# A change to a kernel

A Trainium2 kernel in raw Bass. Each change is traced through the code before it is run; then its result is given, and at the end why.

## The inputs

From the reference program:

~~~python
D_MODEL = 1024
BATCH = 1
SEQ = 1024
DEPTH = 1
DEC_BATCH = 8
DEC_SEQ = 4
PAST_LEN = 4096
PAGE_SIZE = 128
MLA_HEADS = 16
QK_NOPE = 64
QK_ROPE = 32
V_HEAD = 64
Q_LORA = 384
KV_LORA = 256
ROPE_THETA = 10000.0
Q_BLOCK = 128
ATTN_SCALE = (QK_NOPE + QK_ROPE) ** -0.5
SSM_EXPAND = 2
D_INNER = SSM_EXPAND * D_MODEL
SSM_HEADDIM = 64
SSM_HEADS = D_INNER // SSM_HEADDIM
SSM_GROUPS = 4
SSM_STATE = 128
CONV_WIDTH = 4
CONV_DIM = D_INNER + 2 * SSM_GROUPS * SSM_STATE
SSD_CHUNK = 256
D_FF = ((8 * D_MODEL // 3 + 255) // 256) * 256
ALPHA = (2.0 * DEPTH) ** 0.25
BETA = (8.0 * DEPTH) ** -0.25
IN_SPLITS = (Q_LORA, KV_LORA, QK_ROPE, D_INNER, CONV_DIM, SSM_HEADS, 2 * D_MODEL)
IN_OFFSETS = tuple(sum(IN_SPLITS[:i + 1]) for i in range(len(IN_SPLITS) - 1))
D_IN_PROJ = sum(IN_SPLITS)
kernel_name = "hybrid_mla_ssd_gated_deepnorm_step"
~~~

The reference program's inputs, by name, type and shape:

~~~text
x_prompt: float32 [1, 1024, 1024]
x_sample: float32 [8, 4, 1024]
cache_ckv: float32 [1, 320, 128, 256]
cache_kpe: float32 [1, 320, 128, 32]
state_ssm: float32 [1, 8, 32, 64, 128]
state_conv: float32 [1, 8, 3, 3072]
page_table: int32 [8, 32]
w_in: float32 [1, 1024, 7872]
b_gate: float32 [1, 2048]
q_norm_g: float32 [1, 384]
kv_norm_g: float32 [1, 256]
w_uq: float32 [1, 384, 1536]
w_ukv: float32 [1, 256, 2048]
conv_w: float32 [1, 4, 3072]
conv_b: float32 [1, 3072]
dt_bias: float32 [1, 32]
a_log: float32 [1, 32]
d_skip: float32 [1, 32]
ssm_norm_g: float32 [1, 2048]
w_branch_a: float32 [1, 1024, 1024]
w_branch_b: float32 [1, 2048, 1024]
w_out: float32 [1, 1024, 1024]
ln1_g: float32 [1, 1024]
ln1_b: float32 [1, 1024]
w_ffn_gate: float32 [1, 1024, 2816]
w_ffn_up: float32 [1, 1024, 2816]
w_ffn_down: float32 [1, 2816, 1024]
ln2_g: float32 [1, 1024]
ln2_b: float32 [1, 1024]
~~~

## The kernel

This version passes the check below. Parts that the changes do not touch are left out, as marked.

~~~python
from contextlib import ExitStack, contextmanager
import math
import numpy as np
import concourse.bass as bass
from concourse import mybir
F32 = mybir.dt.float32
F32R = mybir.dt.float32r
BF16 = mybir.dt.bfloat16
I32 = mybir.dt.int32
ALU = mybir.AluOpType
ACT = mybir.ActivationFunctionType
AX = mybir.AxisListType.X
P = 128
D_MODEL, SEQ, NB, NT = 1024, 1024, 8, 4
NS = NB * NT
TOK = SEQ + NS
CH = TOK // 3
HEADS, NOPE, ROPE, VH = 16, 64, 32, 64
QH = NOPE + ROPE
QL, KL = 384, 256
PAGE, PAST = 128, 4096
NPG = PAST // PAGE
DI, SH, SP_, SG, SN = 2048, 32, 64, 4, 128
# ... lines 24 to 26 left out
SCALE = QH ** -0.5
# ... lines 28 to 35 left out
class Tally:
    def __init__(self, sem):
        self.sem, self.n, self.loops = sem, 0, []
# ... lines 39 to 43 left out
    def adds(self, by):
        self.n += by
        return by
    def next(self, by=1):
        self.n += by
        return self.value()
    def same(self):
        return self.value()
    def held(self, by=1):
        self.n += by
        return self.value(by)
# ... lines 55 to 59 left out
def looped(eng, count, per):
    begun = {t: t.n for t in per}
    with eng.Fori(0, count) as i:
        for t, p in per.items():
            t.loops.append((i, p, t.n))
        yield i
    wrong = {t.sem.name: t.n - begun[t] for t, p in per.items() if t.n - begun[t] != p}
    assert not wrong, wrong
    for t, p in per.items():
        t.loops.pop()
        t.n += p * (count - 1)
# ... lines 71 to 84 left out
    same = (s[:, None] // NT == s[None, :] // NT)
# ... lines 86 to 111 left out
OUTS = {"y_prompt": (1, SEQ, D_MODEL), "y_sample": (NB, NT, D_MODEL), "ckv_prompt": (1, 1, SEQ, KL),
        "kpe_prompt": (1, 1, SEQ, ROPE), "ssm_prompt": (1, 1, SH, SP_, SN), "conv_prompt": (1, 1, CW - 1, CONV),
        "ckv_sample": (1, NB, NT, KL), "kpe_sample": (1, NB, NT, ROPE), "ssm_sample": (1, NB, SH, SP_, SN),
        "conv_sample": (1, NB, CW - 1, CONV)}
def build(nc, a, o, stop=99, debug=None):
    sems = {}
    taken = {"yt_full0": ("x_full0", 80), "yt_full1": ("x_full1", 64), "gt_full0": ("st_full", 48),
# ... lines 119 to 122 left out
             "f_hi": ("cw_ready", 2), "f_split": ("st_turned", 2), "bank_read0": ("vecs_ready", 2),
             "bank_read1": ("qn_hi", 3), "ssq_ready": ("sq_ready", 5), "ssq_used": ("sq_used", 5),
             "res_half": ("x_whole", 8), "res_free0": ("half_done", 8), "res_free1": ("key_turned", 1),
# ... lines 126 to 132 stand in the diff
        if name not in sems:
            sems[name] = nc.alloc_semaphore(name)
        return sems[name]
    credit = {f"{name}{b}": by for name, by in (("keys_stored", 32), ("q_stored", 16), ("k_stored", 16),
                                                ("v_stored", 16), ("v_free", 1), ("cv_free", 1),
                                                ("so_stored", 16), ("zo_stored", 16),
                                                ("y_out", 3), ("y_stored", 16), ("pre_read", 2),
# ... lines 140 to 146 stand in the diff
            self[name].n = taken[name][1] if name in taken else credit.get(name, 0)
            return self[name]
    def scratch(name, shape):
        if debug is not None and name in debug:
# ... lines 151 to 175 left out
    def const(name):
        at, n = where[name]
        return cst[:, at:at + n]
    ident, ones = const("ident"), const("ones")
    V_GATE, V_QN, V_KVN, V_SSM, V_L1G, V_L1B, V_L2G, V_L2B, V_END = 0, 16, 19, 21, 37, 45, 53, 61, 69
    ps = nc.alloc_psum_tensor("ps", [P, 8, 512], F32)
# ... lines 182 to 202 left out
    ar = Arena(floor)
# ... lines 204 to 207 left out
    ar = Arena(floor)
# ... lines 209 to 212 left out
    kn_hi, kn_lo = ar("kn_hi", [P, 2, TOK], F32R), ar("kn_lo", [P, 2, TOK], F32R)
# ... lines 214 to 222 left out
    ar = Arena(floor + 6 * 64 * (-(-TOK * 4 // 64)))
# ... lines 224 to 232 left out
    ar = Arena(floor)
# ... lines 234 to 236 left out
    ar = Arena(low)
# ... lines 238 to 240 left out
    dt_, da, acs, dte, cdb, sp_u, sp_z, sp_w, sp_p = (ar(n, [P, 9, SH]) for n in
        ("dt_", "da", "acs", "dte", "cdb", "sp_u", "sp_z", "sp_w", "sp_p"))
    cdp = ar("cdp", [P, DI // P, NB])
    HG = SH // SG
    LOADS = 4
# ... lines 246 to 250 left out
    s_g = [ar(f"s_g{b}", [P, HG, P]) for b in range(2)]
    s_e = [ar(f"s_e{b}", [P, HG, P]) for b in range(2)]
    s_xd = [ar(f"s_xd{b}", [P, HG, SP_]) for b in range(2)]
    s_xe = [ar(f"s_xe{b}", [P, HG, SP_]) for b in range(2)]
    s_bt = [ar(f"s_bt{b}", [P, P]) for b in range(2)]
    s_cb = [ar(f"s_cb{b}", [P, P]) for b in range(2)]
    s_y = [ar(f"s_y{b}", [P, 4, P]) for b in range(2)]
    state = ar("state", [P, HG, SP_])
# ... lines 259 to 263 left out
    ar = Arena(low)
    QG = NB * HEADS
    HT = HEADS * NT
    kvb = [ar("kvb0", [P, NPG, KL]), None]
# ... lines 268 to 272 left out
    qpb = ar("qpb", [ROPE, NB, HT])
    qlat = ar("qlat", [P, 2, NB, HT])
# ... lines 275 to 277 left out
    kts = ar("kts", [NS, KL])
    pgi, pgf = ar("pgi", [P, NB], I32), ar("pgf", [P, NB])
    pgx = ar("pgx", [P, NB], mybir.dt.uint32)
    oats = ar("oats", [P, HEADS // 2, NS])
# ... lines 282 to 289 stand in the diff
    qpcur = ar("qpcur", [ROPE, HT])
    at_g = ar.at
    kvb[1], kpb[1] = ar("kvb1", [P, NPG, KL]), ar("kpb1", [P, NPG, ROPE])
    ar = Arena(at_g)
# ... lines 294 to 303 left out
    ar = Arena(low)
# ... lines 305 to 311 left out
    ar = Arena(at_j)
# ... lines 313 to 324 left out
    def _(sp):
# ... lines 326 to 351 left out
        def small_unit():
            def part(j):
# ... lines 354 to 400 left out
        def step(c, g, n=P):
# ... lines 402 to 463 left out
        def load_tile(name, buffer, j, src):
            sp.wait_ge(sem(f"{name}_free{j % 2}"), k[f"{name}_free{j % 2}"].held())
# ... lines 466 to 499 left out
    def _(pool):
# ... lines 501 to 504 left out
        def split(u, s, first=False):
# ... lines 506 to 508 left out
            pool.tensor_tensor(whi[s][:, :], raw[:, u], ones[:, 0:1].broadcast_to([P, UNIT]), ALU.mult).then_inc(sem("unit_hi"), k["unit_hi"].adds(1))
            pool.wait_ge(sem("unit_hi"), k["unit_hi"].same())
            pool.tensor_tensor(wlo[s][:, :], raw[:, u], whi[s][:, :].bitcast(F32), ALU.subtract).then_inc(sem("unit_split"), k["unit_split"].adds(1))
# ... lines 512 to 514 left out
        def split_units(first, end):
            turns, rest = divmod(end - first, RAW)
            if turns:
                with looped(pool, turns, {k["unit_split"]: 4, k["unit_hi"]: 4, k["unit_done"]: 4} |
                            {k[f"raw_full{s}"]: 16 for s in range(RAW)}):
                    for u in range(first, first + RAW):
                        split(u % RAW, u % SPLIT)
            for u in range(end - rest, end):
                split(u % RAW, u % SPLIT)
# ... lines 524 to 535 stand in the diff
        def cached(b, col):
            if b == 1:
                pool.wait_ge(sem("prompt_over"), 1)
            for dst, src in ((kvb[b], a["cache_ckv"][0]), (kpb[b], a["cache_kpe"][0])):
                pool.indirect_dma_start(
                    out=dst[:, :, :].rearrange("p r c -> p (r c)"), out_offset=None,
                    in_=src.rearrange("n (j r) c -> (n j) (r c)", j=4),
                    in_offset=bass.IndirectOffsetOnAxis(ap=col, axis=0)).then_inc(sem(f"kv_full{b}"), k[f"kv_full{b}"].adds(16))
        for q in range(NB):
            if q >= 2:
                pool.wait_ge(sem("olat_read"), k["olat_read"].next())
# ... lines 547 to 550 left out
    def _(pe):
# ... lines 552 to 571 left out
        pe.wait_ge(sem("drow_wide"), 1)
        pe.transpose(ps[:, 6, 128:144], drow2[:, :], ident[0:16, 0:16]).then_inc(sem("vecs_turned"), 1)
        pe.wait_ge(sem("x_split"), k["x_split"].next(2))
        out_free = ["out_free"]
        def products(b, hi, lo, xh, xl, kt, chunks, m=P):
            n = 3 * kt
            for i in range(n):
                j, part = i // 3, i % 3
# ... lines 580 to 608 left out
            last.then_inc(sem("rot_ready"), k["rot_ready"].adds(1))
# ... lines 610 to 703 left out
        last = pe.matmul(ps[0:SH, 4, 0:NS], da[0:NS, 8, :], const("causal_s")[0:NS], start=True, stop=True)
# ... lines 705 to 707 left out
        for j in range(DI // P):
            last = pe.matmul(ps[:, 5, j * NS:(j + 1) * NS], spread[0:SH, j * P:(j + 1) * P], act_[:, SEQ:TOK],
# ... lines 710 to 712 left out
        def ssm_pre(b, l, n=P):
            pe.wait_ge(sem(f"step_full{l}"), k[f"step_full{l}"].next(64))
            pe.wait_ge(sem(f"pre_read{b}"), k[f"pre_read{b}"].held(2))
            for j in range(4):
                pe.transpose(ps[0:n, 2 * b, j * P:(j + 1) * P], s_x[l][:, j, 0:n], ident)
# ... lines 718 to 737 stand in the diff
                pe.matmul(ps[r:r + 64, 4, h // 2 * NS:(h // 2 + 1) * NS], s_xd[0][0:NS, h], s_g[0][0:NS, h, 0:NS],
                          start=h < 2, stop=False, skip_group_check=True)
            for q in range(NB + 1):
                if q < NB:
                    b = q % 2
                    pe.wait_ge(sem(f"si_full{q % LOADS}"), k[f"si_full{q % LOADS}"].next(16))
                    for j in range(4):
                        last = pe.transpose(ps[:, 2 + b, j * P:(j + 1) * P], s_in[q % LOADS][:, j], ident)
                    last.then_inc(sem(f"it_turned"), k[f"it_turned"].adds(1))
                if q:
                    b = (q - 1) % 2
                    pe.wait_ge(sem(f"it_ready{b}"), k[f"it_ready{b}"].next())
                    for h in range(HG):
                        r = 64 * (h % 2)
                        c = h // 2 * NS + (q - 1) * NT
                        last = pe.matmul(ps[r:r + 64, 4, c:c + NT], s_it[b][:, h // 2, r:r + 64], s_e[0][:, h, (q - 1) * NT:q * NT],
                                         start=False, stop=h == HG - 1, skip_group_check=True)
                    last.then_inc(sem("off_done"), k["off_done"].adds(1))
                    pe.wait_ge(sem("u_ready"), k["u_ready"].next())
                    pe.wait_ge(sem(f"new_out{b}"), k[f"new_out{b}"].held())
                    for j in range(4):
                        last = pe.matmul(ps[:, 6 + b, j * P:(j + 1) * P], s_u[b][:, j * P:(j + 1) * P], s_bt[0][0:NS, :],
# ... lines 760 to 767 stand in the diff
            ssm_pre(0, 0)
            for c in range(8):
                ssm_pre((c + 1) % 2, *(((c + 1) % LOADS,) if c < 7 else (LOADS, NS)))
                ssm_main(c % 2)
            pe.wait_ge(sem("state_ready"), k["state_ready"].next())
            for j in range(4):
                last = pe.transpose(ps[:, 7, j * P:(j + 1) * P], state[:, 2 * j:2 * j + 2].rearrange("p h q -> p (h q)"), ident)
            last.then_inc(sem("end_turned"), k["end_turned"].adds(1))
# ... lines 776 to 780 left out
        def scores(n):
# ... lines 782 to 784 left out
            pe.wait_ge(sem(f"s_read{n % 2}"), k[f"s_read{n % 2}"].held())
# ... lines 786 to 790 left out
            last = pe.matmul(ps[:, 2 * (n % 2) + at // 512, at % 512:at % 512 + P], ident_b[:, :], after_b[:, :], start=False, stop=True,
                             skip_group_check=True)
            last.then_inc(sem("s_ready"), k["s_ready"].adds(1))
        def turn_probs(n):
            q = n % NQ
            pe.wait_ge(sem(f"s_read{n % 2}"), k[f"s_read{n % 2}"].same())
            for part in range(1 + (q >= 4)):
                pe.wait_ge(sem(f"pt_read{part}"), k[f"pt_read{part}"].held())
                for j in range(part * 4, min(q + 1, part * 4 + 4)):
                    last = pe.transpose(ps[:, 4 + part, j % 4 * P:(j % 4 + 1) * P], pr[n % 2][:, j * P:(j + 1) * P], ident)
                last.then_inc(sem(f"t_ready{part}"), k[f"t_ready{part}"].adds(1))
        def weigh(n):
            b, q = n // NQ, n % NQ
            for part in range(1 + (q >= 4)):
                pe.wait_ge(sem(f"pt_read{part}"), k[f"pt_read{part}"].same())
            pe.wait_ge(sem(f"o_read{n % 2}"), k[f"o_read{n % 2}"].held())
# ... lines 807 to 809 left out
        def attention_pair(final):
# ... lines 811 to 821 left out
            for part in range(2):
                pe.wait_ge(sem(f"pt_read{part}"), k[f"pt_read{part}"].held())
                for j in range(4):
                    last = pe.transpose(ps[:, 4 + part, j * P:(j + 1) * P], ob[:, part * 4 + j, :], ident)
                last.then_inc(sem(f"t_ready{part}"), k[f"t_ready{part}"].adds(1))
# ... lines 827 to 847 left out
            for h in range(HEADS):
                last = pe.matmul(ps[:, j, h * NS:(h + 1) * NS], ukt[:, h, j * P:(j + 1) * P], qs[:, h, :], start=True, stop=True)
# ... lines 850 to 856 stand in the diff
                    pe.wait_ge(sem(f"gr_read{e}"), k[f"gr_read{e}"].held(2))
                    for j in range(2):
                        for r in range(2):
                            pe.transpose(ps[:, 4 + e, (2 * j + r) * P:(2 * j + r + 1) * P], kvb[b][:, gr * 2 + r, j * P:(j + 1) * P], ident)
                    for r in range(2):
# ... lines 862 to 868 stand in the diff
                    for r in range(2):
                        c = (gr - 1) * 2 + r
                        out = ps[:, c // 8, c % 8 * HT:(c % 8 + 1) * HT]
# ... lines 872 to 874 left out
            for i in range(2):
                pe.matmul(ps[0:NS, 6, 0:HT], kns[:, i, :], qcur[:, i], start=i == 0, stop=False)
            pe.matmul(ps[0:NS, 6, 0:HT], krs[:, :], qpcur[:, :], start=False, stop=True).then_inc(sem("scores_ready"), k["scores_ready"].adds(1))
            pe.wait_ge(sem("max_ready"), k["max_ready"].next())
# ... lines 879 to 899 stand in the diff
                last = pe.matmul(ps[r:r + 64, 0, h // 2 * NS:(h // 2 + 1) * NS], wkv[:, j, h * P + NOPE:(h + 1) * P], olat[:, j, h, :],
                                 start=j == 0, stop=j == 1)
# ... lines 902 to 980 left out
    def _(act):
# ... lines 982 to 1105 left out
            act.activation(s_e[b][:, :, 0:n], s_a[l][:, :, 0:n], ACT.Exp).then_inc(sem("e_ready"), k["e_ready"].adds(1))
            act.wait_ge(sem("pre_ready"), k["pre_ready"].next())
            act.activation(s_bt[b][0:n, :], ps[0:n, 2 * b + 1, 0:P], ACT.Copy).then_inc(sem(f"pre_read{b}"), k[f"pre_read{b}"].adds(1))
            act.wait_ge(sem("dm_ready"), k["dm_ready"].next())
            act.activation(s_g[b][0:n, :, 0:n], s_g[b][0:n, :, 0:n], ACT.Relu, scale=-1.0).then_inc(sem("relu_ready"), k["relu_ready"].adds(1))
            act.wait_ge(sem("relu_ready"), k["relu_ready"].same())
            act.activation(s_g[b][0:n, :, 0:n], s_g[b][0:n, :, 0:n], ACT.Exp, scale=-1.0).then_inc(sem("exp_ready"), k["exp_ready"].adds(1))
# ... lines 1113 to 1116 left out
        with looped(act, SG, {k[n]: 9 for n in ("relu_ready", "pre_ready", "e_ready", "dm_ready", "exp_ready")} |
# ... lines 1118 to 1125 left out
            act.wait_ge(sem("end_read"), k["end_read"].next())
            act.dma_start(o["ssm_prompt"][0, 0].rearrange("h p n -> (h p) n")[bass.ds(g * 512, 512), :]
                                             .rearrange("(j p) n -> p j n", p=P), stout[:, :, :]).then_inc(sem("st_stored"), k["st_stored"].adds(16))
            for q in range(NB + 1):
                if q < NB:
                    b = q % 2
                    act.wait_ge(sem("it_turned"), k["it_turned"].next())
                    if q >= 2:
                        act.wait_ge(sem("off_done"), k["off_done"].next())
                    act.activation(s_it[b][:, :, :], ps[:, 2 + b, :].rearrange("p (j n) -> p j n", n=P), ACT.Copy).then_inc(sem(f"it_ready{b}"), k[f"it_ready{b}"].adds(1))
                if q:
# ... lines 1137 to 1139 left out
                    act.dma_start(dst.rearrange("(j p) n -> p j n", p=P), s_new[(q - 1) % LOADS][:, :, :]).then_inc(sem(f"new_stored{(q - 1) % LOADS}"), k[f"new_stored{(q - 1) % LOADS}"].adds(16))
            act.wait_ge(sem("off_done"), k["off_done"].next(2))
            y_store(0, g, SEQ, NS)
        act.wait_ge(sem("st_stored"), k["st_stored"].same())
# ... lines 1144 to 1156 left out
        def attention_pair(i, final):
            for n in range(16):
                if n == 0:
                    act.wait_ge(sem("t_ready0"), k["t_ready0"].same())
                else:
                    act.wait_ge(sem("t_ready0"), k["t_ready0"].next())
# ... lines 1163 to 1170 left out
            act.wait_ge(sem("att_stored"), k["att_stored"].same())
# ... lines 1172 to 1174 left out
            act.dma_start(d_att[bass.ds(i * P, P), 0:SEQ], att[:, :]).then_inc(sem("att_stored"), k["att_stored"].adds(16))
# ... lines 1176 to 1180 left out
        act.wait_ge(sem("att_stored"), k["att_stored"].same())
# ... lines 1182 to 1188 left out
        for j in range(2):
            act.activation(qlat[:, j].rearrange("p b (h t) -> p b h t", t=NT),
                                               ps[:, j, :].rearrange("p (h b t) -> p b h t", h=HEADS, t=NT), ACT.Copy).then_inc(sem("qlat_ready"), k["qlat_ready"].adds(1))
        def sequence(b):
# ... lines 1193 to 1201 stand in the diff
        act.dma_start(d_att[:, SEQ:TOK].rearrange("(j p) n -> p j n", p=P), oats[:, :, :]).then_inc(sem("stored"), k["stored"].adds(16))
        act.wait_ge(sem("stored"), k["stored"].same())
# ... lines 1204 to 1206 left out
        def root(b, to, n):
            act.activation(thirds(to[:, :]), out3(b), ACT.Sqrt, bias=epsc[:, 1:2], scale=1.0 / n).then_inc(sem(f"res_free{b}"), k[f"res_free{b}"].adds(1))
        for g in range(4):
            act.wait_ge(sem("ssq_used"), k["ssq_used"].next(4))
            root(0, rsrow, DI // SG)
# ... lines 1212 to 1229 left out
        def layer_norm(g, b, split):
            act.wait_ge(sem("mean_ready"), k["mean_ready"].next())
            act.activation(thirds(murow[:, :]), out3(0), ACT.Copy, scale=1.0 / D_MODEL).then_inc(sem("res_free0"), k["res_free0"].adds(1))
# ... lines 1233 to 1239 left out
            for e in range(KT):
                act.wait_ge(sem("scaled"), k["scaled"].next())
                act.activation(mm[:, e], mm[:, e], ACT.Identity, bias=vecs[:, b + e:b + e + 1],
                                                     scale=vecs[:, g + e:g + e + 1]).then_inc(sem("affine_ready"), k["affine_ready"].adds(1))
# ... lines 1244 to 1277 left out
    def _(dve):
# ... lines 1279 to 1281 left out
                        drow[:, :].unsqueeze(2).broadcast_to([16, 2, 64])).then_inc(sem("drow_wide"), 1)
# ... lines 1283 to 1293 left out
        dve.wait_ge(sem("vecs_turned"), 1)
# ... lines 1295 to 1306 left out
            dve.reciprocal(rs[:, j0], rs[:, j0]).then_inc(sem("dve_step"), k["dve_step"].adds(1))
            dve.wait_ge(sem("dve_step"), k["dve_step"].same())
# ... lines 1309 to 1318 left out
            dve.wait_ge(sem("rot_ready"), k["rot_ready"].next())
            dve.tensor_tensor(thirds(rot[b][R0:R1]), ps[R0:R1, 3 * b:3 * b + 3, 0:CH],
                                                    thirds(rope_t[R0:R1, 1]), ALU.mult).then_inc(sem(f"out_free{b}"), k[f"out_free{b}"].adds(1))
            dve.tensor_tensor(rows_, rows_, rope_t[R0:R1, 0], ALU.mult).then_inc(sem("dve_step"), k["dve_step"].adds(1))
            dve.wait_ge(sem("dve_step"), k["dve_step"].same())
# ... lines 1324 to 1350 left out
            dve.memset(xraw[b][:, 0:CW - 1], 0.0).then_inc(sem("dve_step"), k["dve_step"].adds(1))
        dve.wait_ge(sem("cw_ready"), k["cw_ready"].same())
        dve.wait_ge(sem("dve_step"), k["dve_step"].same())
        for b in range(2):
            k[f"out_free{b}"].n += 8
        with looped(dve, NCONV // 2, {k["dve_step"]: 8, k["conv_a"]: 14} | {k[f"{n}{b}"]: 1 for b in range(2)
                                                             for n in ("out_free", "conv_done", "cv_free")}) as i:
            for b in range(2):
# ... lines 1359 to 1363 left out
                dve.tensor_copy(xs7[b][:, :, 0:3], cw[:, bass.ds(t, 1), 5:29].rearrange("p a (s t) -> p (a s) t", t=3)).then_inc(sem("dve_step"), k["dve_step"].adds(1))
                dve.tensor_copy(xs7[b][:, :, 3:7], xraw[b][:, 3 + SEQ:].rearrange("p (s t) -> p s t", t=NT)).then_inc(sem("dve_step"), k["dve_step"].adds(1))
                dve.tensor_copy(ccol[:, bass.ds(t, 1), 0:3].rearrange("p a b -> p (a b)"), xraw[b][:, SEQ:SEQ + 3]).then_inc(sem("dve_step"), k["dve_step"].adds(1))
                dve.tensor_scalar(cv[b][:, 0:SEQ], xraw[b][:, 0:SEQ], tap(0), tap(4), ALU.mult, ALU.add).then_inc(sem("conv_a"), 1)
                dve.wait_ge(sem("dve_step"), k["dve_step"].same())
                dve.tensor_copy(ccol[:, bass.ds(t, 1), 3:27].rearrange("p a (s t) -> p (a s) t", t=3), xs7[b][:, :, 4:7]).then_inc(sem("dve_step"), k["dve_step"].adds(1))
                dve.tensor_scalar(sample, xs7[b][:, :, 0:NT], tap(0), tap(4), ALU.mult, ALU.add).then_inc(sem("conv_a"), 1)
# ... lines 1371 to 1390 left out
        step = k["dve_step"]
        dve.wait_ge(sem("prep_full"), k["prep_full"].next(48))
        dve.wait_ge(sem("dt_turned"), k["dt_turned"].next())
        dve.memset(dt_[:, 8], 0.0).then_inc(step.sem, step.adds(1))
        dve.wait_ge(step.sem, step.same())
        dve.tensor_copy(dt_[:, 0:8], ps[:, 6, 0:256].rearrange("p (a h) -> p a h", h=SH)).then_inc(step.sem, step.adds(1))
        dve.wait_ge(step.sem, step.same())
        dve.tensor_copy(dt_[0:NS, 8], ps[0:NS, 6, 256:288]).then_inc(step.sem, step.adds(1))
        dve.wait_ge(step.sem, step.same())
        dve.tensor_tensor(dt_[:, :, :], dt_[:, :, :], hb[:, 0:1].broadcast_to([P, 9, SH]), ALU.add).then_inc(step.sem, step.adds(1))
        dve.wait_ge(step.sem, step.same())
        dve.tensor_scalar(sp_w[:, :, :], dt_[:, :, :], -1.0, None, ALU.mult).then_inc(step.sem, step.adds(1))
        dve.wait_ge(step.sem, step.same())
        dve.tensor_tensor(sp_w[:, :, :], sp_w[:, :, :], dt_[:, :, :], ALU.max).then_inc(sem("abs_ready"), k["abs_ready"].adds(1))
# ... lines 1405 to 1407 left out
        dve.reciprocal(sp_z[:, :, :], sp_z[:, :, :]).then_inc(step.sem, step.adds(1))
# ... lines 1409 to 1421 left out
        dve.tensor_scalar(dt_[:, :, :], dt_[:, :, :], 0.0, None, ALU.max).then_inc(step.sem, step.adds(1))
        dve.wait_ge(step.sem, step.same())
        dve.scalar_tensor_tensor(out=dt_[:, :, :], in0=sp_p[:, :, :], scalar=2.0, in1=dt_[:, :, :], op0=ALU.mult, op1=ALU.add).then_inc(step.sem, step.adds(1))
        dve.wait_ge(step.sem, step.same())
        dve.wait_ge(sem("rate_ready"), k["rate_ready"].next())
        dve.scalar_tensor_tensor(out=da[:, :, :], in0=dt_[:, :, :], scalar=-1.0,
                                                   in1=hb[:, 1:2].broadcast_to([P, 9, SH]), op0=ALU.mult, op1=ALU.mult).then_inc(sem("da_ready"), k["da_ready"].adds(1))
# ... lines 1429 to 1431 left out
        dve.memset(dte[:, 8], 0.0).then_inc(step.sem, step.adds(1))
        dve.wait_ge(step.sem, step.same())
        dve.tensor_copy(acs[:, 0:8], ps[:, 0, 0:256].rearrange("p (a h) -> p a h", h=SH)).then_inc(step.sem, step.adds(1))
        dve.wait_ge(step.sem, step.same())
        dve.tensor_copy(acs[0:NS, 8], ps[0:NS, 0, 256:288]).then_inc(step.sem, step.adds(1))
        dve.wait_ge(step.sem, step.same())
        dve.tensor_tensor(dte[:, 0:8], ps[:, 1, 0:256].rearrange("p (a h) -> p a h", h=SH), acs[:, 0:8], ALU.subtract).then_inc(step.sem, step.adds(1))
# ... lines 1439 to 1446 stand in the diff
            wide = lambda t, m: by_head(t[:, :, :], c, g)[0:n].unsqueeze(2).broadcast_to([n, HG, m])
            dve.wait_ge(sem(f"step_full{l}"), k[f"step_full{l}"].next(64))
# ... lines 1449 to 1493 stand in the diff
                                                       const("batch")[0:NS, q:q + 1], None, ALU.mult).then_inc(sem("u_ready"), k["u_ready"].adds(1))
                if q:
                    b = (q - 1) % 2
                    dve.wait_ge(sem("upd_ready"), k["upd_ready"].next())
                    l = (q - 1) % LOADS
                    dve.wait_ge(sem(f"new_stored{l}"), k[f"new_stored{l}"].held(16))
                    for j in range(4):
                        last = dve.scalar_tensor_tensor(
                            out=s_new[l][:, j], in0=s_in[l][:, j], in1=ps[:, 6 + b, j * P:(j + 1) * P], op0=ALU.mult, op1=ALU.add,
                            scalar=cdp[:, :, :].rearrange("p j q -> p (j q)")[:, bass.ds(g * (4 * NB) + (j * NB + q - 1), 1)])
                    last.then_inc(sem(f"new_out{b}"), k[f"new_out{b}"].adds(1))
            dve.wait_ge(sem("off_done"), k["off_done"].next(8))
# ... lines 1506 to 1508 left out
        dve.wait_ge(sem("pages_full"), k["pages_full"].next(16 * NB))
        dve.tensor_copy(pgf[:, :], pgi[:, :]).then_inc(step.sem, step.adds(1))
        dve.wait_ge(step.sem, step.same())
        dve.tensor_scalar(pgf[:, :], pgf[:, :], 4.0, const("quarter"), ALU.mult, ALU.add).then_inc(step.sem, step.adds(1))
# ... lines 1513 to 1515 left out
        dve.tensor_copy(after_b[:, :], const("after")).then_inc(sem("bf_ready"), k["bf_ready"].adds(1))
        def row_max(n):
# ... lines 1518 to 1520 left out
            dve.tensor_reduce(rowmax[:, n:n + 1], src, AX, ALU.max).then_inc(step.sem, step.adds(1))
            dve.wait_ge(step.sem, step.same())
            dve.tensor_scalar(negmax[:, n:n + 1], rowmax[:, n:n + 1], -SCALE, None, ALU.mult).then_inc(sem("m_ready"), k["m_ready"].adds(1))
        def out_norm(n):
            b, q = n // NQ, n % NQ
            dve.wait_ge(sem("o_ready"), k["o_ready"].next())
            dve.reciprocal(rowinv[:, n:n + 1], rowsum[:, n:n + 1]).then_inc(step.sem, step.adds(1))
# ... lines 1528 to 1530 left out
        def attention_pair(final):
            for n in range(16):
# ... lines 1533 to 1536 left out
                dve.wait_ge(sem("t_ready0"), k["t_ready0"].next())
# ... lines 1538 to 1540 left out
            dve.wait_ge(sem("t_ready0"), k["t_ready0"].next())
            dve.wait_ge(sem("att_stored"), k["att_stored"].held(16))
            dve.tensor_copy(att[:, 0:512], ps[:, 4, :]).then_inc(sem("pt_read0"), k["pt_read0"].adds(1))
        row_max(0)
        with looped(dve, HEADS // 2 - 1, {k["s_ready"]: 16, step: 32, k["m_ready"]: 16, k["o_ready"]: 16, k["t_ready0"]: 17,
                                          k["pt_read0"]: 17, k["att_stored"]: 16, k["o_read0"]: 8, k["o_read1"]: 8}):
            attention_pair(False)
        attention_pair(True)
# ... lines 1549 to 1555 stand in the diff
        dve.wait_ge(sem("qlat_ready"), k["qlat_ready"].next(2))
        def sequence(b, q):
            dve.tensor_copy(qcur[:, :, :], qlat[:, :, bass.ds(q, 1), :].rearrange("p k a n -> p (k a) n")).then_inc(step.sem, step.adds(1))
            dve.tensor_copy(qpcur[:, :], qpb[:, bass.ds(q, 1), :].rearrange("p a n -> p (a n)")).then_inc(sem("cur_ready"), k["cur_ready"].adds(1))
# ... lines 1560 to 1571 stand in the diff
            dve.tensor_scalar(mdiag[:, :], ident[0:HT, 0:HT], mcol[:, 0:1], None, ALU.mult).then_inc(sem("diag_ready"), k["diag_ready"].adds(1))
# ... lines 1573 to 1591 stand in the diff
        dve.wait_ge(sem("os_ready"), k["os_ready"].next())
        dve.tensor_copy(oats[:, :, :], ps[:, 0, 0:256].rearrange("p (j n) -> p j n", n=NS)).then_inc(sem("oats_ready"), k["oats_ready"].adds(1))
        if stop < 7:
# ... lines 1595 to 1603 left out
        def group_norm(g):
            dve.wait_ge(sem("res_free0"), k["res_free0"].next())
            dve.reciprocal(rsrow[:, :], rsrow[:, :]).then_inc(step.sem, step.adds(1))
# ... lines 1607 to 1610 left out
        def group_lo(g):
            for j in range(4):
                dve.wait_ge(sem("g_hi"), k["g_hi"].next())
                dve.tensor_tensor(alo[:, 4 * (g % 2) + j], yz[:, j], ahi[:, 4 * (g % 2) + j].bitcast(F32), ALU.subtract).then_inc(sem("g_split"), k["g_split"].adds(1))
        def att_lo(g, j0):
            for j in range(j0, j0 + 2):
                dve.wait_ge(sem("g_hi"), k["g_hi"].next())
                dve.wait_ge(sem(f"yt_full{j % 2}"), k[f"yt_full{j % 2}"].next(16))
                dve.tensor_tensor(alo[:, 4 * g + j], yt[j % 2][:, :], ahi[:, 4 * g + j].bitcast(F32), ALU.subtract).then_inc(sem(f"yt_free{j % 2}"), k[f"yt_free{j % 2}"].adds(1))
        def merged_lo(e0, e1):
            for e in range(e0, e1):
                dve.wait_ge(sem("g_hi"), k["g_hi"].next())
                dve.tensor_tensor(alo[:, e], mm[:, e], ahi[:, e].bitcast(F32), ALU.subtract).then_inc(sem("g_split"), k["g_split"].adds(1))
# ... lines 1624 to 1708 left out
        def down(last=False):
# ... lines 1710 to 1751 left out
~~~

## The check

Each version is built for the chip and then run in the instruction-level simulator with its race detector on. The run must end, and the outputs must be finite and agree with the reference within bounds. A version can fail by a data race, a semaphore race, a deadlock, NaN or inf, wrong values, a read of memory that it has not written, or a refusal by the build. The simulator fills memory that was never written with NaN and refuses most reads of bytes that still belong to an earlier tile.

## Change 1, to the kernel above

~~~diff
--- before.py
+++ after.py
@@ -126,7 +126,8 @@
              "yt_free0": ("qn_normed", 3), "yt_free1": ("kn_normed", 2), "gt_free0": ("q_turned", 16),
              "gt_free1": ("v_turned", 16), "step_full2": ("keys_stored0", 192), "step_full3": ("keys_stored1", 160),
              "step_full4": ("q_stored0", 144), "si_full2": ("k_stored0", 144), "si_full3": ("k_stored1", 144),
-             "new_stored2": ("v_stored0", 144), "new_stored3": ("v_stored1", 144), "ec_ready": ("rot_ready", 17)}
+             "new_stored2": ("v_stored0", 144), "new_stored3": ("v_stored1", 144), "ec_ready": ("rot_ready", 17),
+             "state_read": ("kn_hi", 2), "xe_ready": ("drow_wide", 1), "xd_ready": ("vecs_turned", 1)}
     def sem(name):
         if name in taken:
             return sem(taken[name][0])
@@ -140,7 +141,7 @@
                                                 ("new_out", 2), ("new_stored", 16),
                                                 ("s_read", 1), ("o_read", 1), ("pt_read", 1),
                                                 ("gr_read", 2))
-              for b in range(2)} | {"st_stored": 16, "att_stored": 16, "t_ready0": 1, "scores_read": 1}
+              for b in range(2)} | {"st_stored": 16, "att_stored": 16, "t_ready0": 1, "olat_read": 1}
     class Counts(dict):
         def __missing__(self, name):
             self[name] = Tally(sem(name))
@@ -282,8 +283,10 @@
     kvt = [ar(f"kvt{b}", [P, 4, P]) for b in range(2)]
     kpt = [ar(f"kpt{b}", [ROPE, 2, P]) for b in range(2)]
     pb_ = ar("pb_", [P, NPG + 1, HT])
-    snew = ar("snew", [P, HT])
+    mx5 = ar("mx5", [P, 5, HT])
+    snew = mx5[:, 4]
     mx_, mb_, ls_, ri_ = (ar(n, [P, HT]) for n in ("mx_", "mb_", "ls_", "ri_"))
+    CK = NPG // 4
     mcol = ar("mcol", [HT, 1])
     mdiag = ar("mdiag", [HT, HT])
     qcur = ar("qcur", [P, 2, HT])
@@ -524,12 +527,16 @@
         split_units(4, UNITS.get(stop, 74))
         if stop < 4:
             return
-        with looped(pool, SG, {k["e_ready"]: 9, k["ec_ready"]: 9}):
+        with looped(pool, SG, {k["e_ready"]: 9, k["ec_ready"]: 9, k["xd_ready"]: 9, k["xe_ready"]: 9}) as g:
             for c in range(9):
                 b, l, n = (c % 2, c % LOADS, P) if c < 8 else (0, LOADS, NS)
                 pool.wait_ge(sem("e_ready"), k["e_ready"].next())
                 pool.tensor_tensor(s_e[b][:, :, 0:n], s_e[b][:, :, 0:n], s_c[l][:, 0:n].unsqueeze(1).broadcast_to([P, HG, n]),
                                    ALU.mult).then_inc(sem("ec_ready"), k["ec_ready"].adds(1))
+                pool.wait_ge(sem("xd_ready"), k["xd_ready"].next())
+                to_end = dte[:, :, :].rearrange("p a h -> p (a h)")[0:n, bass.ds(g * HG + c * SH, HG)]
+                pool.tensor_tensor(s_xe[b][0:n], s_xd[b][0:n], to_end.unsqueeze(2).broadcast_to([n, HG, SP_]),
+                                   ALU.mult).then_inc(sem("xe_ready"), k["xe_ready"].adds(1))
         if stop < 5:
             return
         pool.wait_ge(sem("index_ready"), k["index_ready"].next())
@@ -718,20 +725,24 @@
             pe.transpose(ps[0:n, 2 * b + 1, 0:P], s_b[l][:, 0:n], ident)
             pe.matmul(ps[0:n, 2 * b + 1, P:P + n], s_b[l][:, 0:n], s_c[l][:, 0:n], start=True, stop=True).then_inc(sem("pre_ready"), k["pre_ready"].adds(1))
         def ssm_main(b):
-            pe.wait_ge(sem("g_ready"), k["g_ready"].next())
+            pe.wait_ge(sem(f"pre_read{b}"), k[f"pre_read{b}"].same())
+            pe.wait_ge(sem("xe_ready"), k["xe_ready"].next())
+            pe.wait_ge(sem("state_ready"), k["state_ready"].next())
+            pe.matmul(ps[:, 6, :], s_bt[b][:, :], s_xe[b][:, :].rearrange("p h q -> p (h q)"), start=True, stop=True).then_inc(sem("prod_ready"), k["prod_ready"].adds(1))
             pe.wait_ge(sem("ec_ready"), k["ec_ready"].next())
             pe.wait_ge(sem(f"y_out{b}"), k[f"y_out{b}"].held())
-            pe.wait_ge(sem("state_ready"), k["state_ready"].next())
+            out = lambda h: ps[64 * (h % 2):64 * (h % 2) + 64, 4 + b, h // 2 * P:(h // 2 + 1) * P]
             for h in range(HG):
-                r = 64 * (h % 2)
-                out = ps[r:r + 64, 4 + b, h // 2 * P:(h // 2 + 1) * P]
-                pe.matmul(out, s_xd[b][:, h], s_g[b][:, h], start=True, stop=False)
-                last = pe.matmul(out, state[:, h], s_e[b][:, h], start=False, stop=True)
+                last = pe.matmul(out(h), state[:, h], s_e[b][:, h], start=h < 2, stop=False, skip_group_check=True)
+            last.then_inc(sem("state_read"), k["state_read"].adds(1))
+            pe.wait_ge(sem("g_ready"), k["g_ready"].next())
+            for h in range(HG):
+                last = pe.matmul(out(h), s_xd[b][:, h], s_g[b][:, h], start=False, stop=h >= HG - 2, skip_group_check=True)
             last.then_inc(sem("y_ready"), k["y_ready"].adds(1))
-            pe.matmul(ps[:, 6, :], s_bt[b][:, :], s_xe[b][:, :].rearrange("p h q -> p (h q)"), start=True, stop=True).then_inc(sem("prod_ready"), k["prod_ready"].adds(1))
         def ssm_samples():
             pe.wait_ge(sem("g_ready"), k["g_ready"].next())
             pe.wait_ge(sem("ec_ready"), k["ec_ready"].next())
+            pe.wait_ge(sem("xe_ready"), k["xe_ready"].next())
             pe.wait_ge(sem("y_out0"), k["y_out0"].held())
             for h in range(HG):
                 r = 64 * (h % 2)
@@ -760,8 +771,8 @@
                                          start=True, stop=True)
                     last.then_inc(sem("upd_ready"), k["upd_ready"].adds(1))
         two = lambda d: pairs(k, d)
-        with looped(pe, SG, {k[n]: 9 for n in ("pre_ready", "g_ready", "ec_ready", "state_ready")} |
-                            {k[n]: 8 for n in ("y_ready", "prod_ready", "it_turned", "off_done", "u_ready", "upd_ready")} |
+        with looped(pe, SG, {k[n]: 9 for n in ("pre_ready", "g_ready", "ec_ready", "xe_ready", "state_ready")} |
+                            {k[n]: 8 for n in ("y_ready", "prod_ready", "state_read", "it_turned", "off_done", "u_ready", "upd_ready")} |
                             {k["end_turned"]: 1, k["step_full4"]: 64, k["pre_read0"]: 10, k["pre_read1"]: 8, k["y_out0"]: 5,
                              k["y_out1"]: 4} | two({"it_ready": 4, "new_out": 4}) |
                             {k[f"{n}{l}"]: by for l in range(LOADS) for n, by in (("step_full", 128), ("si_full", 32))}):
@@ -850,7 +861,6 @@
         last.then_inc(sem("lat_ready"), k["lat_ready"].adds(1))
         def sequence(b):
             pe.wait_ge(sem(f"kv_full{b}"), k[f"kv_full{b}"].next(32))
-            pe.wait_ge(sem("cur_ready"), k["cur_ready"].next())
             for gr in range(17):
                 if gr < 16:
                     e = gr % 2
@@ -862,7 +872,8 @@
                         last = pe.transpose(ps[0:ROPE, 6 + e, r * P:(r + 1) * P], kpb[b][:, gr * 2 + r, :], ident)
                     last.then_inc(sem("gr_turned"), k["gr_turned"].adds(1))
                 if gr == 0:
-                    pe.wait_ge(sem("scores_read"), k["scores_read"].held())
+                    pe.wait_ge(sem("cur_ready"), k["cur_ready"].next())
+                    pe.wait_ge(sem("olat_read"), k["olat_read"].held())
                 if gr:
                     e = (gr - 1) % 2
                     pe.wait_ge(sem(f"gr_read{e}"), k[f"gr_read{e}"].same())
@@ -879,21 +890,23 @@
             pe.matmul(ps[0:HT, 4, 0:P], mx_[:, :], ident, start=True, stop=True).then_inc(sem("maxt_ready"), k["maxt_ready"].adds(1))
             pe.wait_ge(sem("diag_ready"), k["diag_ready"].next())
             pe.matmul(ps[:, 5, 0:HT], ones[0:HT, :], mdiag[:, :], start=True, stop=True).then_inc(sem("maxb_ready"), k["maxb_ready"].adds(1))
-            pe.wait_ge(sem("probs_ready"), k["probs_ready"].next())
+            for c in range(5):
+                if c != 1:
+                    pe.wait_ge(sem("probs_ready"), k["probs_ready"].next(2 if c == 0 else 1))
+                for j in range(2):
+                    out = ps[:, j, 0:HT]
+                    for r in range(c * CK, min(c * CK + CK, NPG)):
+                        pe.matmul(out, kvb[b][:, r, j * P:(j + 1) * P], pb_[:, r, :], start=r == 0, stop=False)
+                    if c == 4:
+                        pe.matmul(out, kts[:, j * P:(j + 1) * P], pb_[0:NS, NPG, :], start=False, stop=True)
             pe.wait_ge(sem("part_ready"), k["part_ready"].next())
-            pe.matmul(ps[:, 7, 0:HT], ones, ls_[:, :], start=True, stop=True)
-            for j in range(2):
-                out = ps[:, 6, P + j * HT:P + (j + 1) * HT]
-                for r in range(NPG):
-                    pe.matmul(out, kvb[b][:, r, j * P:(j + 1) * P], pb_[:, r, :], start=r == 0, stop=False)
-                last = pe.matmul(out, kts[:, j * P:(j + 1) * P], pb_[0:NS, NPG, :], start=False, stop=True)
-            last.then_inc(sem("olat_ready"), k["olat_ready"].adds(1))
-            pe.wait_ge(sem("olat_read"), k["olat_read"].next())
-        with looped(pe, NB // 2, {k[n]: v for n, v in (("cur_ready", 2), ("gr_turned", 32), ("scores_read", 2), ("scores_ready", 2),
-                    ("max_ready", 2), ("maxt_ready", 2), ("diag_ready", 2), ("maxb_ready", 2), ("probs_ready", 2),
+            pe.matmul(ps[:, 2, 0:HT], ones, ls_[:, :], start=True, stop=True).then_inc(sem("olat_ready"), k["olat_ready"].adds(1))
+        with looped(pe, NB // 2, {k[n]: v for n, v in (("cur_ready", 2), ("gr_turned", 32), ("scores_ready", 2),
+                    ("max_ready", 2), ("maxt_ready", 2), ("diag_ready", 2), ("maxb_ready", 2), ("probs_ready", 10),
                     ("part_ready", 2), ("olat_ready", 2), ("olat_read", 2))} | pairs(k, {"kv_full": 32, "gr_read": 32})):
             sequence(0)
             sequence(1)
+        pe.wait_ge(sem("olat_read"), k["olat_read"].same())
         for h in range(HEADS):
             r = 64 * (h % 2)
             for j in range(2):
@@ -1193,9 +1206,11 @@
             for gr in range(16):
                 act.wait_ge(sem("gr_turned"), k["gr_turned"].next())
                 act.activation(kvt[gr % 2][:, :, :], ps[:, 4 + gr % 2, :].rearrange("p (a n) -> p a n", n=P), ACT.Copy).then_inc(sem(f"gr_read{gr % 2}"), k[f"gr_read{gr % 2}"].adds(1))
-            act.wait_ge(sem("sub_ready"), k["sub_ready"].next())
-            act.activation(pb_[:, :, :], pb_[:, :, :], ACT.Exp, scale=SCALE).then_inc(sem("probs_ready"), k["probs_ready"].adds(1))
-        with looped(act, NB // 2, {k["gr_turned"]: 32, k["sub_ready"]: 2, k["probs_ready"]: 2, k["gr_read0"]: 16, k["gr_read1"]: 16}):
+            for c in range(5):
+                act.wait_ge(sem("sub_ready"), k["sub_ready"].next())
+                part = pb_[:, c * CK:min(c * CK + CK, NPG + 1), :]
+                act.activation(part, part, ACT.Exp, scale=SCALE).then_inc(sem("probs_ready"), k["probs_ready"].adds(1))
+        with looped(act, NB // 2, {k["gr_turned"]: 32, k["sub_ready"]: 10, k["probs_ready"]: 10, k["gr_read0"]: 16, k["gr_read1"]: 16}):
             sequence(0)
             sequence(1)
         act.wait_ge(sem("oats_ready"), k["oats_ready"].next())
@@ -1439,8 +1454,6 @@
         dve.wait_ge(step.sem, step.same())
         dve.tensor_tensor(dte[0:NS, 8], ps[0:NS, 1, 256:288], acs[0:NS, 8], ALU.subtract).then_inc(sem("ends_ready"), k["ends_ready"].adds(1))
         dve.wait_ge(sem("prep_read"), k["prep_read"].next(2))
-        dve.tensor_tensor(dte[:, :, :], dte[:, :, :], dt_[:, :, :], ALU.mult).then_inc(step.sem, step.adds(1))
-        dve.wait_ge(step.sem, step.same())
         dve.wait_ge(sem("prep_read"), k["prep_read"].next(1))
         by_head = lambda t, c, g: t.rearrange("p a h -> p (a h)")[:, bass.ds(c * SH + g * HG, HG)]
         def ssm_prep(b, l, g, c, n=P):
@@ -1449,45 +1462,47 @@
             dve.tensor_tensor(s_g[b][0:n, :, 0:n], s_a[l][0:n, :, 0:n], wide(acs, n), ALU.subtract).then_inc(sem("dm_ready"), k["dm_ready"].adds(1))
             dve.wait_ge(sem("pre_ready"), k["pre_ready"].next())
             xt = ps[0:n, 2 * b, :].rearrange("p (h q) -> p h q", q=SP_)
-            dve.tensor_tensor(s_xd[b][0:n], xt, wide(dt_, SP_), ALU.mult).then_inc(step.sem, step.adds(1))
-            dve.tensor_tensor(s_xe[b][0:n], xt, wide(dte, SP_), ALU.mult).then_inc(step.sem, step.adds(1))
+            dve.tensor_tensor(s_xd[b][0:n], xt, wide(dt_, SP_), ALU.mult).then_inc(sem("xd_ready"), k["xd_ready"].adds(1))
             dve.wait_ge(sem(f"pre_read{b}"), k[f"pre_read{b}"].next())
             dve.tensor_tensor(s_cb[b][0:n, 0:n], ps[0:n, 2 * b + 1, P:P + n],
-                                                    (const("causal") if n == P else const("causal_s"))[0:n, :], ALU.mult).then_inc(sem(f"pre_read{b}"), k[f"pre_read{b}"].adds(1))
+                              (const("causal") if n == P else const("causal_s"))[0:n, :], ALU.mult).then_inc(sem(f"pre_read{b}"), k[f"pre_read{b}"].adds(1))
+        def ssm_decays(b, n=P):
             dve.wait_ge(sem(f"pre_read{b}"), k[f"pre_read{b}"].same())
             dve.wait_ge(sem("exp_ready"), k["exp_ready"].next())
             dve.tensor_tensor(s_g[b][0:n, :, 0:n], s_g[b][0:n, :, 0:n],
-                                               s_cb[b][0:n, 0:n].unsqueeze(1).broadcast_to([n, HG, n]), ALU.mult).then_inc(sem("g_ready"), k["g_ready"].adds(1))
+                              s_cb[b][0:n, 0:n].unsqueeze(1).broadcast_to([n, HG, n]), ALU.mult).then_inc(sem("g_ready"), k["g_ready"].adds(1))
         def ssm_y(b, l, g, n=P):
             dve.wait_ge(sem(f"y_stored{b}"), k[f"y_stored{b}"].held(16))
             for j in range(4):
                 last = dve.scalar_tensor_tensor(out=s_y[b][:, j, 0:n], in0=s_x[l][:, j, 0:n], scalar=dskip[:, bass.ds(g * 4 + j, 1)],
                                                 in1=ps[:, 4 + b, j * n:(j + 1) * n], op0=ALU.mult, op1=ALU.add)
             last.then_inc(sem(f"y_out{b}"), k[f"y_out{b}"].adds(1))
-        def ssm_post(b, l, g, c):
-            dve.wait_ge(sem("y_ready"), k["y_ready"].next())
-            ssm_y(b, l, g)
-            dve.wait_ge(sem("prod_ready"), k["prod_ready"].next())
+        def ssm_state(g, c):
+            dve.wait_ge(sem("state_read"), k["state_read"].next())
             dve.tensor_tensor(state[:, :, :], state[:, :, :], by_head(cdb[:, :, :], c, g).unsqueeze(2).broadcast_to([P, HG, SP_]), ALU.mult).then_inc(step.sem, step.adds(1))
             dve.wait_ge(step.sem, step.same())
+            dve.wait_ge(sem("prod_ready"), k["prod_ready"].next())
             dve.tensor_tensor(state[:, :, :], state[:, :, :], ps[:, 6, :].rearrange("p (h q) -> p h q", q=SP_), ALU.add).then_inc(sem("state_ready"), k["state_ready"].adds(1))
-        with looped(dve, SG, {k[n]: 9 for n in ("pre_ready", "dm_ready", "exp_ready", "g_ready", "state_ready")} |
-                             {k[n]: 8 for n in ("y_ready", "prod_ready", "u_ready", "upd_ready", "off_done")} |
-                             {step: 26, k["end_turned"]: 1, k["st_stored"]: 16, k["end_read"]: 1, k["step_full4"]: 64} |
+        with looped(dve, SG, {k[n]: 9 for n in ("pre_ready", "dm_ready", "xd_ready", "exp_ready", "g_ready", "state_ready")} |
+                             {k[n]: 8 for n in ("y_ready", "prod_ready", "state_read", "u_ready", "upd_ready", "off_done")} |
+                             {step: 8, k["xe_ready"]: 9, k["end_turned"]: 1, k["st_stored"]: 16, k["end_read"]: 1, k["step_full4"]: 64} |
                              {k[f"{n}{b}"]: by * (5 - b) for n, by in (("pre_read", 2), ("y_out", 1), ("y_stored", 16)) for b in range(2)} |
                              pairs(k, {"new_out": 4}) |
                              {k[f"{n}{l}"]: by for l in range(LOADS) for n, by in (("step_full", 128), ("new_stored", 32))}) as g:
             dve.memset(state[:, :, :], 0.0).then_inc(sem("state_ready"), k["state_ready"].adds(1))
             ssm_prep(0, 0, g, 0)
+            ssm_decays(0)
             for c in range(8):
-                if c < 7:
-                    ssm_prep((c + 1) % 2, (c + 1) % LOADS, g, c + 1)
-                else:
-                    ssm_prep(0, LOADS, g, 8, NS)
-                ssm_post(c % 2, c % LOADS, g, c)
+                b, n = (c + 1) % 2, P if c < 7 else NS
+                ssm_prep(b, (c + 1) % LOADS if c < 7 else LOADS, g, c + 1, n)
+                ssm_state(g, c)
+                ssm_decays(b, n)
+                dve.wait_ge(sem("y_ready"), k["y_ready"].next())
+                ssm_y(c % 2, c % LOADS, g)
             dve.wait_ge(sem("end_turned"), k["end_turned"].next())
             dve.wait_ge(sem("st_stored"), k["st_stored"].held(16))
             dve.tensor_copy(stout[:, :, :], ps[:, 7, :].rearrange("p (j n) -> p j n", n=P)).then_inc(sem("end_read"), k["end_read"].adds(1))
+            dve.wait_ge(sem("xe_ready"), k["xe_ready"].next(9))
             for q in range(NB + 1):
                 if q < NB:
                     dve.tensor_scalar(s_u[q % 2][:, :], s_xe[0][0:NS].rearrange("p h q -> p (h q)"),
@@ -1549,7 +1564,7 @@
         if stop < 6:
             return
         dve.wait_ge(sem("late_full"), k["late_full"].next(96))
-        dve.memset(snew[:, :], -1e30).then_inc(step.sem, step.adds(1))
+        dve.memset(snew, -1e30).then_inc(step.sem, step.adds(1))
         dve.tensor_copy(qpb[:, :, :].rearrange("p b (h t) -> p b h t", t=NT),
                              qps[:, :, :].rearrange("p h (b t) -> p b h t", t=NT)).then_inc(step.sem, step.adds(1))
         dve.wait_ge(step.sem, step.same())
@@ -1560,12 +1575,15 @@
             for gr in range(16):
                 dve.wait_ge(sem("gr_turned"), k["gr_turned"].next())
                 dve.tensor_copy(kpt[gr % 2][:, :, :], ps[0:ROPE, 6 + gr % 2, 0:2 * P].rearrange("p (a n) -> p a n", n=P)).then_inc(sem(f"gr_read{gr % 2}"), k[f"gr_read{gr % 2}"].adds(1))
+                if gr % 4 == 1 and gr > 1:
+                    scores = ps[:, (gr - 5) // 4, :].rearrange("p (r n) -> p n r", n=HT)
+                    dve.tensor_reduce(mx5[:, (gr - 5) // 4], scores, AX, ALU.max).then_inc(step.sem, step.adds(1))
+            bank = lambda c: ps[:, c, :].rearrange("p (r n) -> p r n", n=HT)
             dve.wait_ge(sem("scores_ready"), k["scores_ready"].next())
-            all_scores = ps[:, 0:4, :].rearrange("p a (r n) -> p (a r) n", n=HT)
-            dve.tensor_reduce(mx_[:, :], all_scores.rearrange("p r n -> p n r"), AX, ALU.max).then_inc(step.sem, step.adds(1))
+            dve.tensor_reduce(mx5[:, 3], bank(3).rearrange("p r n -> p n r"), AX, ALU.max).then_inc(step.sem, step.adds(1))
             dve.tensor_tensor(snew[0:NS, :], ps[0:NS, 6, 0:HT], const("newkeys")[0:NS, bass.ds(q * HT, HT)], ALU.add).then_inc(step.sem, step.adds(1))
             dve.wait_ge(step.sem, step.same())
-            dve.tensor_tensor(mx_[:, :], mx_[:, :], snew[:, :], ALU.max).then_inc(sem("max_ready"), k["max_ready"].adds(1))
+            dve.tensor_reduce(mx_[:, :], mx5[:, :, :].rearrange("p r n -> p n r"), AX, ALU.max).then_inc(sem("max_ready"), k["max_ready"].adds(1))
             dve.wait_ge(sem("maxt_ready"), k["maxt_ready"].next())
             dve.tensor_reduce(mcol[:, :], ps[0:HT, 4, 0:P], AX, ALU.max).then_inc(step.sem, step.adds(1))
             dve.wait_ge(step.sem, step.same())
@@ -1573,19 +1591,21 @@
             dve.wait_ge(sem("maxb_ready"), k["maxb_ready"].next())
             dve.tensor_copy(mb_[:, :], ps[:, 5, 0:HT]).then_inc(step.sem, step.adds(1))
             dve.wait_ge(step.sem, step.same())
-            dve.tensor_tensor(pb_[:, 0:NPG, :], all_scores, mb_[:, :].unsqueeze(1).broadcast_to([P, NPG, HT]), ALU.subtract).then_inc(sem("scores_read"), k["scores_read"].adds(1))
-            dve.tensor_tensor(pb_[:, NPG, :], snew[:, :], mb_[:, :], ALU.subtract).then_inc(sem("sub_ready"), k["sub_ready"].adds(1))
-            dve.wait_ge(sem("probs_ready"), k["probs_ready"].next())
+            for c in range(4):
+                dve.tensor_tensor(pb_[:, c * CK:(c + 1) * CK, :], bank(c), mb_[:, :].unsqueeze(1).broadcast_to([P, CK, HT]),
+                                  ALU.subtract).then_inc(sem("sub_ready"), k["sub_ready"].adds(1))
+            dve.tensor_tensor(pb_[:, NPG, :], snew, mb_[:, :], ALU.subtract).then_inc(sem("sub_ready"), k["sub_ready"].adds(1))
+            dve.wait_ge(sem("probs_ready"), k["probs_ready"].next(5))
             dve.tensor_reduce(ls_[:, :], pb_[:, :, :].rearrange("p r n -> p n r"), AX, ALU.add).then_inc(sem("part_ready"), k["part_ready"].adds(1))
             dve.wait_ge(sem("olat_ready"), k["olat_ready"].next())
-            dve.reciprocal(ri_[:, :], ps[:, 7, 0:HT]).then_inc(step.sem, step.adds(1))
+            dve.reciprocal(ri_[:, :], ps[:, 2, 0:HT]).then_inc(step.sem, step.adds(1))
             dve.wait_ge(step.sem, step.same())
             out = olat[:, :, :, bass.ds(q * NT, NT)]
-            dve.tensor_tensor(out, ps[:, 6, P:2 * P].rearrange("p (k h t) -> p k h t", k=2, t=NT),
+            dve.tensor_tensor(out, ps[:, 0:2, 0:HT].rearrange("p k (h t) -> p k h t", t=NT),
                                                  ri_[:, :].rearrange("p (h t) -> p h t", t=NT).unsqueeze(1).broadcast_to([P, 2, HEADS, NT]), ALU.mult).then_inc(sem("olat_read"), k["olat_read"].adds(1))
-        with looped(dve, NB // 2, {k[n]: v for n, v in (("cur_ready", 2), ("gr_turned", 32), ("scores_read", 2), ("scores_ready", 2),
-                    ("max_ready", 2), ("maxt_ready", 2), ("diag_ready", 2), ("maxb_ready", 2), ("probs_ready", 2), ("sub_ready", 2),
-                    ("part_ready", 2), ("olat_ready", 2), ("olat_read", 2), ("dve_step", 12))} |
+        with looped(dve, NB // 2, {k[n]: v for n, v in (("cur_ready", 2), ("gr_turned", 32), ("scores_ready", 2),
+                    ("max_ready", 2), ("maxt_ready", 2), ("diag_ready", 2), ("maxb_ready", 2), ("probs_ready", 10), ("sub_ready", 10),
+                    ("part_ready", 2), ("olat_ready", 2), ("olat_read", 2), ("dve_step", 18))} |
                     pairs(k, {"gr_read": 16})) as i:
             sequence(0, i * 2)
             sequence(1, i * 2 + 1)
~~~

### Trace

1. Hunks in order.
- `taken`: `state_read` reuses `kn_hi` from 2, `xe_ready` reuses `drow_wide` from 1, `xd_ready` reuses `vecs_turned` from 1.
- `credit`: `scores_read` 1 goes, `olat_read` 1 comes.
- SBUF: `mx5` [P,5,64] replaces `snew`, which becomes `mx5[:, 4]`. `CK` = 8.
- Pool: computes `s_xe` from `s_xd` and `dte`.
- PE SSM: order becomes product (bank 6), state part, then `s_xd` part (bank 4+b). `ssm_samples` waits `xe_ready`. Loop counts change.
- PE decode: `cur_ready` wait moves after the gr 0 transposes, output goes to banks 0 and 1 in five parts, the sum to bank 2.
- ACT: five exps per sequence.
- DVE SSM: `dte*dt_` removed, prep split into prep and decays, state update before y.
- DVE decode: per-bank maxima, five subtractions, new sources for the output.

2. Reused semaphores. `drow_wide` has one DVE increment and `pe.wait_ge(sem("drow_wide"), 1)`. `vecs_turned` has one PE increment and DVE's wait for 1. The first new increments need `pre_ready`, which PE issues after its old wait, and the DVE's own old wait precedes its `xd_ready`. The first values are 2 and match tallies starting at 1. `kn_hi` at 2 agrees with KL/128 = 2; its increments are left out, as are some of the other `taken` lines.

3. SSM counts per g. DVE `step`: the old 26 was 9·2 + 8; the two per prep are gone, leaving 8. `xd_ready` 9, `exp_ready` and `g_ready` 1+8 = 9, `state_ready` 1+8 = 9, `state_read` 8, `xe_ready.next(9)` = 9. PE: `xe_ready` 8+1, `state_ready` 8+1, `pre_read0` 5·2 = 10. Pool: 9 each. All agree.

4. Is `s_xe` the same quantity? Old: x·(dte·dt_). New: (x·dt_)·dte, the same up to rounding. Pool's index `g * HG + c * SH` matches `by_head`. `dte` is finished before `prep_read`, the DVE waits on that, and Pool waits `xd_ready` from the DVE. Operands are SBUF fp32, so Pool may take them.

5. Can Pool overwrite `s_xe[b]` while PE reads it? `xd_ready` for chunk c comes in DVE iteration c-1, after `ssm_state(g, c-2)` waited `prod_ready`. That covers chunk c-2. For chunk 8, `s_xe[0]` was last read at chunk 6: same chain. In the next g, chunk 0 follows the `s_u` reads: those fed `u_ready`, PE, and `upd_ready`, which the DVE waited for.

6. Can the DVE overwrite `s_xd[b]` under Pool or PE? Prep(c) follows `y_ready` for c-2, whose matmuls PE issues after waiting `xe_ready` for c-2. After the samples, `off_done` follows PE's added `xe_ready` wait. The line `dve.wait_ge(sem("xe_ready"), ...next(9))` covers the `s_u` reads as well.

7. `s_bt[b]` is now read before `g_ready`. PE waits `pre_read{b}.same()`. For c = 0, `held(2)` moved n from 2 to 4, and `same()` asks for 4: ACT's copy and the DVE's `s_cb`. `ssm_pre(1)` touches only the other b, so the value belongs to chunk 0. At c = 7, `ssm_pre(0, LOADS, NS)` changes b = 0 and the main uses b = 1. Closed.

8. State. PE waits `state_ready`, the product writes bank 6 after the DVE's add of the previous chunk read it, and the state matmuls end in `state_read`. The DVE multiplies only after that, waits `step`, waits `prod_ready`, and adds. MATMULs complete in program order, so the increment on the last one covers all eight.

9. Bank 4+b accumulation. h = 0 starts on partitions 0–63, h = 1 on 64–127; each clears the bank's bits on its quadrants. h = 2..7 find clear bits and overwrite their own columns. The second pass has start False everywhere and adds. No later start touches that bank before `y_ready`. The Trainium skill's PSUM page allows exactly this: first_mm only on the first matmul of a bank and quadrant, with disjoint columns. Both halves get a stop at h = 6 and 7.

10. Does the new order cycle? DVE: memset, prep(0), decays(0), prep(1), state(0). PE: pre(0), pre(1), main(0), needing xe(0), from Pool after `e_ready`(0) and xd(0), both earlier. state(0) gets `state_read` before PE needs `g_ready`(0), already given. decays(1) needs exp(1), which depends on `dm_ready`(1), already given. At c = 7 prep(8) needs `pre_ready`(8), which PE issues before main(7). No cycle on printed lines; ACT's `y_store` placement is left out, but the old prep(c+1) also needed its exp before y(c).

11. Decode maxima. PE iteration gr writes scores for slots 2(gr-1), 2(gr-1)+1, so bank 0 is complete after gr = 4. The DVE reduces bank 0 after `gr_turned` of gr = 5, whose transposes PE issues after those scores. During it PE writes slot 8, bank 1, so no same-bank overlap. gr 9 gives bank 1, gr 13 bank 2; bank 3 waits `scores_ready`. All five rows of `mx5` are written before the final reduce; row 4's lower partitions hold the -1e30 memset. `dve_step`: 1+3+1+1+1+1+1 = 9, two sequences 18. Matches.

12. Output into banks 0 and 1 while scores are being subtracted? PE first waits `probs_ready` by 2: exps 0 and 1, hence subtractions of banks 0 and 1, are done. c = 1 has no wait, and c = 2, 3, 4 take one each: 5 per sequence, 10 per turn. The sum into bank 2 follows `part_ready`, after all five. Each output bank has a single start at r = 0 and one stop at kts; interleaving j alternates banks only. `pb_` parts are 8, 8, 8, 8, 1 rows.

13. Next sequence. Scores in banks 0–2 start after `olat_read.held()`: first wait 1, second 2, final `same()` 9. Pool's first `next()` now asks for 2, the credit plus sequence 0, which is right for refilling `kvb[0]`. The code raising credits is left out; `t_ready0` and `att_stored` use the same scheme.

14. Transposes of gr 0 now precede `cur_ready`. Bank 4: the DVE's `mcol` read precedes `diag_ready`, which PE waited. Bank 6: the `snew` read precedes `max_ready`. Banks 5 and 7 come after `cur_ready`. For the very first sequence, bank 4's last reader on printed lines is the DVE's `att` copy. Whether PE has waited for it rests on lines 827–847, left out; `lat_ready` needs `ukt` and `qs` prepared there. Undecided, no fault visible.

15. Operands: one PSUM input per DVE instruction. The output multiply keeps rank four, and its PSUM side, strides 512 and 1, folds simply. `mx5` adds 1024 bytes; the total cannot be formed.

16. Weighing: no fault follows from printed lines. The riskiest new access is the write of banks 0 and 1 over scores, closed by `next(2 if c == 0 else 1)`. Residual risk lies in first-sequence bank 4 and the left-out semaphore table. The forecast is a pass.

Verdict before the run: it passes the check (chance of passing: 83 in 100).

### Result

The version passed the check.

## Why change 1 passed

A near version failed with a data race:

~~~text
PsumBankConflict: PSUM bank conflict (core 0): PE WRITE(ps) and the earlier DVE READ(ps) both use PSUM bank 1, partitions 0-31, and nothing orders them: the earlier instruction is DVE instruction #1643 and engine PE is only synchronized with DVE instructions through #1642.
Prior Instruction I-12535 : DVE TensorTensor out=[dt.float32@pb__171_set+512:[[2112, 128], [1, 512]]] in=[dt.float32@ps_set+512:[[4096, 128], [1, 512]], dt.float32@mb__174_set:[[64, 128], [0, 8], [1, 64]]] op=AluOpType.subtract  update:S[sub_ready]++1
[cut]
~~~

From that version to this one:

~~~diff
--- before.py
+++ after.py
@@ -892,5 +892,6 @@
             pe.matmul(ps[:, 5, 0:HT], ones[0:HT, :], mdiag[:, :], start=True, stop=True).then_inc(sem("maxb_ready"), k["maxb_ready"].adds(1))
             for c in range(5):
-                pe.wait_ge(sem("probs_ready"), k["probs_ready"].next())
+                if c != 1:
+                    pe.wait_ge(sem("probs_ready"), k["probs_ready"].next(2 if c == 0 else 1))
                 for j in range(2):
                     out = ps[:, j, 0:HT]
~~~

The easiest place to break is the reuse of score banks for the decode output. PE's part c = 0 runs `for j in range(2)` and writes `ps[:, j, 0:HT]`, so it opens both bank 0 and bank 1. DVE reads those banks in two separate instructions, `bank(0)` and `bank(1)`, each adding one to `sub_ready`. ACT turns each into one `probs_ready`. One `probs_ready` therefore proves only that bank 0 has been read.

The line that holds is `k["probs_ready"].next(2 if c == 0 else 1)` under `if c != 1`. PE waits for two exps before its first write, then one each for c = 2, 3 and 4: five per sequence, ten per turn, as the loop declares.

The near version waited `next()` for every c, also five in total, but only one before the first write. Its message names PE's write and DVE's subtract reading `ps_set+512`, which is bank 1, with PE synchronized through #1642 and the read being #1643. #1642 is likely the bank 0 subtraction. The deciding rule, from the code and the message, is that the wait must cover the last read of every bank that the next write opens. The Trainium skill's PSUM page adds that two engines on one bank and quadrant at once is a hardware error.

The trace in hindsight. Step 12 decided it: it asked whether both banks had been subtracted before the first output write and closed that with the wait by 2, the very line that the near version lacks. No step's conclusion proved false, but step 11 words one detail wrongly: `snew[0:NS, :]` overwrites partitions 0–31 of row 4, so the -1e30 memset stays in partitions 32–127, not in the lower ones. Recounting confirms `dve_step` at 9 per sequence and 18 per turn, the old SSM `step` of 26 falling to 8, and `olat_read` waits of 1, 2 and finally 9. Step 4 rests on left-out ACT lines for `dte` being complete before `prep_read`; step 2 on the left-out increments of `kn_hi`; step 13 on the left-out raising of credits; step 10 on the placement of `y_store`; step 14 left bank 4 in the first sequence open. The pass settles these for the simulator only.

To carry over. When a matmul output is moved onto PSUM banks that another engine still reads piece by piece, count how many pieces the wait before the first write covers, against every bank that the first group of writes opens. A correct total per loop does not show this.
